# Prologue rework: x loaded and squared in halves, transposes of x moved to other PSUM banks, two low parts of the first weight quad computed on GpSimd

A Trainium2 kernel in raw Bass, reviewed for correctness before it was run.

## The reference

~~~python
import math
import jax, jax.numpy as jnp
from jax import lax
import numpy as np
D_MODEL = 1024
BATCH = 1
SEQ = 256
DEPTH = 1
ATTN_GROUPS = ((128, 1), (512, 4), (2048, 16))
N_ATTN_GROUPS = len(ATTN_GROUPS)
ATTN_HEADS = 8
ATTN_HEAD_DIM = D_MODEL // 16
ATTN_GROUP_WIDTH = ATTN_HEADS * ATTN_HEAD_DIM
ATTN_QKV_WIDTH = N_ATTN_GROUPS * ATTN_GROUP_WIDTH
RET_HEADS = 4
RET_KEY_DIM = D_MODEL // 8
RET_VALUE_DIM = 2 * RET_KEY_DIM
RET_QK_WIDTH = RET_HEADS * RET_KEY_DIM
RET_V_WIDTH = RET_HEADS * RET_VALUE_DIM
RET_CHUNK = 128
N_BRANCHES = 2
IN_SPLITS = (ATTN_QKV_WIDTH, ATTN_QKV_WIDTH, ATTN_QKV_WIDTH,
             RET_QK_WIDTH, RET_QK_WIDTH, RET_V_WIDTH, RET_V_WIDTH,
             D_MODEL, D_MODEL)
IN_WIDTH = sum(IN_SPLITS)
N_EXPERT_GROUPS = 4
EXPERTS_PER_GROUP = 8
N_EXPERTS = N_EXPERT_GROUPS * EXPERTS_PER_GROUP
TOP_K_IN_GROUP = 2
EXPERT_FF = D_MODEL // 2
EPS = 1e-6
kernel_name = "hybrid_dilated_attn_retention_hmoe_block"
def rms_norm(x, g):
    xf = x.astype(jnp.float32)
    y = xf * lax.rsqrt(jnp.mean(xf * xf, axis=-1, keepdims=True) + EPS)
    return (y * g.astype(jnp.float32)).astype(x.dtype)
def alibi_slopes(n):
    return jnp.exp2(-8.0 * jnp.arange(1, n + 1, dtype=jnp.float32) / n)
def dilated_window_attention(q, k, v, slopes, window, dilation):
    B, S, H, Dh = q.shape
    n_back = window // dilation
    blk = n_back
    L = S // dilation
    nb = -(-L // blk)
    Lp = nb * blk
    def to_blocks(t):
        t = t.reshape(B, L, dilation, H, Dh)
        t = jnp.pad(t, ((0, 0), (0, Lp - L), (0, 0), (0, 0), (0, 0)))
        t = t.reshape(B, nb, blk, dilation, H, Dh)
        return t.transpose(0, 3, 4, 1, 2, 5)
    def with_prev(t):
        prev = jnp.pad(t, ((0, 0), (0, 0), (0, 0), (1, 0), (0, 0), (0, 0)))[:, :, :, :-1]
        return jnp.concatenate([prev, t], axis=4)
    qb, kb, vb = to_blocks(q), to_blocks(k), to_blocks(v)
    kk, vv = with_prev(kb), with_prev(vb)
    s = jnp.einsum('brhnqc,brhnkc->brhnqk', qb, kk,
                   preferred_element_type=jnp.float32) * (Dh ** -0.5)
    qi = jnp.arange(blk)[:, None]
    kj = jnp.arange(2 * blk)[None, :]
    rel = qi + blk - kj
    blk_idx = jnp.arange(nb)[:, None, None]
    valid = (rel >= 0) & (rel <= n_back) & ((blk_idx > 0) | (kj >= blk))
    bias = -slopes[:, None, None, None] * (rel * dilation).astype(jnp.float32)
    s = jnp.where(valid, s + bias, -jnp.inf)
    m = jnp.max(s, axis=-1, keepdims=True)
    p = jnp.exp(s - m)
    den = jnp.sum(p, axis=-1, keepdims=True)
    o = jnp.einsum('brhnqk,brhnkc->brhnqc', p, vv.astype(jnp.float32)) / den
    lse = (m + jnp.log(den))[..., 0]
    o = o.transpose(0, 3, 4, 1, 2, 5).reshape(B, Lp, dilation, H, Dh)[:, :L]
    lse = lse.transpose(0, 3, 4, 1, 2).reshape(B, Lp, dilation, H)[:, :L]
    return o.reshape(B, S, H, Dh), lse.reshape(B, S, H)
def retention_chunkwise(q, k, v):
    B, S, H, Dk = q.shape
    Dv = v.shape[-1]
    C = RET_CHUNK
    nc = S // C
    log_g = jnp.log1p(-jnp.exp2(-5.0 - jnp.arange(H, dtype=jnp.float32)))
    pos = jnp.arange(C, dtype=jnp.float32)
    diff = pos[:, None] - pos[None, :]
    decay_in = jnp.where(diff >= 0, jnp.exp(log_g[:, None, None] * jnp.maximum(diff, 0.0)), 0.0)
    xi = jnp.exp(log_g[:, None] * (pos + 1.0))[..., None]
    zeta = jnp.exp(log_g[:, None] * (C - 1.0 - pos))[..., None]
    g_chunk = jnp.exp(log_g * C)[:, None, None]
    def chunks(t):
        return t.astype(jnp.float32).reshape(B, nc, C, H, t.shape[-1]).transpose(1, 0, 3, 2, 4)
    qc, kc, vc = chunks(q), chunks(k) * (Dk ** -0.5), chunks(v)
    def step(state, inp):
        qi, ki, vi = inp
        att = jnp.einsum('bhqd,bhkd->bhqk', qi, ki) * decay_in
        inner = jnp.einsum('bhqk,bhkv->bhqv', att, vi)
        cross = jnp.einsum('bhqd,bhdv->bhqv', qi, state) * xi
        state = g_chunk * state + jnp.einsum('bhkd,bhkv->bhdv', ki * zeta, vi)
        return state, inner + cross
    state0 = jnp.zeros((B, H, Dk, Dv), jnp.float32)
    _, y = lax.scan(step, state0, (qc, kc, vc))
    return y.transpose(1, 0, 3, 2, 4).reshape(B, S, H, Dv)
def hier_moe(h, w_gr, b_gr, w_er, b_er, w_gate, w_up, w_down):
    N = h.shape[0]
    g_prob = jax.nn.softmax((h @ w_gr + b_gr).astype(jnp.float32), axis=-1)
    g_val, g_idx = lax.top_k(g_prob, 1)
    g_onehot = jax.nn.one_hot(g_idx[:, 0], N_EXPERT_GROUPS, dtype=jnp.float32)
    e_logit = (h @ w_er + b_er).astype(jnp.float32).reshape(N, N_EXPERT_GROUPS, EXPERTS_PER_GROUP)
    e_sel = jnp.einsum('nge,ng->ne', e_logit, g_onehot)
    e_val, e_idx = lax.top_k(e_sel, TOP_K_IN_GROUP)
    e_w = jax.nn.softmax(e_val, axis=-1)
    e_gate = jnp.sum(e_w[..., None] * jax.nn.one_hot(e_idx, EXPERTS_PER_GROUP, dtype=jnp.float32), axis=1)
    gate = (g_val[:, 0:1] * g_onehot)[:, :, None] * e_gate[:, None, :]
    wg = w_gate.reshape(N_EXPERT_GROUPS, EXPERTS_PER_GROUP, D_MODEL, EXPERT_FF)
    wu = w_up.reshape(N_EXPERT_GROUPS, EXPERTS_PER_GROUP, D_MODEL, EXPERT_FF)
    wd = w_down.reshape(N_EXPERT_GROUPS, EXPERTS_PER_GROUP, EXPERT_FF, D_MODEL)
    y = jnp.zeros((N, D_MODEL), jnp.float32)
    for grp in range(N_EXPERT_GROUPS):
        a = jnp.einsum('nd,edf->enf', h, wg[grp])
        u = jnp.einsum('nd,edf->enf', h, wu[grp])
        hid = jax.nn.silu(a) * u * gate[:, grp].T[:, :, None]
        y = y + jnp.einsum('enf,efd->nd', hid, wd[grp])
    return y
def setup_inputs(seed: int = 0) -> dict:
    key = jax.random.key(seed)
    ks = jax.random.split(key, 16)
    f32 = jnp.float32
    nrm = lambda k, shape, fan_in: jax.random.normal(k, shape, f32) * (fan_in ** -0.5)
    gain = lambda k, shape: 1.0 + 0.01 * jax.random.normal(k, shape, f32)
    return {
        "x": jax.random.normal(ks[0], (BATCH, SEQ, D_MODEL), f32),
        "g_mix": gain(ks[1], (DEPTH, D_MODEL)),
        "w_in": nrm(ks[2], (DEPTH, D_MODEL, IN_WIDTH), D_MODEL),
        "w_attn_branch": nrm(ks[3], (DEPTH, ATTN_GROUP_WIDTH, D_MODEL), ATTN_GROUP_WIDTH),
        "w_ret_branch": nrm(ks[4], (DEPTH, RET_V_WIDTH, D_MODEL), RET_V_WIDTH),
        "w_out": nrm(ks[5], (DEPTH, D_MODEL, D_MODEL), D_MODEL),
        "g_ffn": gain(ks[6], (DEPTH, D_MODEL)),
        "w_group_router": nrm(ks[7], (DEPTH, D_MODEL, N_EXPERT_GROUPS), D_MODEL),
        "b_group_router": 0.01 * jax.random.normal(ks[8], (DEPTH, N_EXPERT_GROUPS), f32),
        "w_expert_router": nrm(ks[9], (DEPTH, D_MODEL, N_EXPERTS), D_MODEL),
        "b_expert_router": 0.01 * jax.random.normal(ks[10], (DEPTH, N_EXPERTS), f32),
        "w_gate": nrm(ks[11], (DEPTH, N_EXPERTS, D_MODEL, EXPERT_FF), D_MODEL),
        "w_up": nrm(ks[12], (DEPTH, N_EXPERTS, D_MODEL, EXPERT_FF), D_MODEL),
        "w_down": nrm(ks[13], (DEPTH, N_EXPERTS, EXPERT_FF, D_MODEL), EXPERT_FF),
        "g_final": gain(ks[14], (D_MODEL,)),
    }
def reference(x, g_mix, w_in, w_attn_branch, w_ret_branch, w_out, g_ffn,
              w_group_router, b_group_router, w_expert_router, b_expert_router,
              w_gate, w_up, w_down, g_final):
    B, S, D = x.shape
    slopes = alibi_slopes(ATTN_HEADS)
    split_at = np.cumsum(np.array(IN_SPLITS))[:-1].tolist()
    for layer in range(DEPTH):
        h = rms_norm(x, g_mix[layer])
        proj = h @ w_in[layer]
        qa, ka, va, qr, kr, vr, gr_swish, gate_a, gate_r = jnp.split(proj, split_at, axis=-1)
        qa = qa.reshape(B, S, N_ATTN_GROUPS, ATTN_HEADS, ATTN_HEAD_DIM)
        ka = ka.reshape(B, S, N_ATTN_GROUPS, ATTN_HEADS, ATTN_HEAD_DIM)
        va = va.reshape(B, S, N_ATTN_GROUPS, ATTN_HEADS, ATTN_HEAD_DIM)
        outs, lses = [], []
        for gi, (window, dilation) in enumerate(ATTN_GROUPS):
            o, l = dilated_window_attention(qa[:, :, gi], ka[:, :, gi], va[:, :, gi],
                                            slopes, window, dilation)
            outs.append(o)
            lses.append(l)
        mix_w = jax.nn.softmax(jnp.stack(lses, axis=0), axis=0)
        o_attn = jnp.einsum('gbsh,gbshc->bshc', mix_w, jnp.stack(outs, axis=0))
        o_attn = o_attn.reshape(B, S, ATTN_GROUP_WIDTH).astype(x.dtype)
        yr = retention_chunkwise(qr.reshape(B, S, RET_HEADS, RET_KEY_DIM),
                                 kr.reshape(B, S, RET_HEADS, RET_KEY_DIM),
                                 vr.reshape(B, S, RET_HEADS, RET_VALUE_DIM))
        mu = jnp.mean(yr, axis=-1, keepdims=True)
        var = jnp.mean(jnp.square(yr - mu), axis=-1, keepdims=True)
        yr = ((yr - mu) * lax.rsqrt(var + EPS)).reshape(B, S, RET_V_WIDTH)
        o_ret = (jax.nn.silu(gr_swish.astype(jnp.float32)) * yr).astype(x.dtype)
        merged = (jax.nn.sigmoid(gate_a) * (o_attn @ w_attn_branch[layer])
                  + jax.nn.sigmoid(gate_r) * (o_ret @ w_ret_branch[layer]))
        x = x + merged @ w_out[layer]
        h2 = rms_norm(x, g_ffn[layer]).reshape(B * S, D)
        y = hier_moe(h2, w_group_router[layer], b_group_router[layer],
                     w_expert_router[layer], b_expert_router[layer],
                     w_gate[layer], w_up[layer], w_down[layer])
        x = x + y.reshape(B, S, D).astype(x.dtype)
    return rms_norm(x, g_final)
_drawn_inputs = setup_inputs
def setup_inputs(seed=0):
    import zlib
    import numpy as np
    out = dict(_drawn_inputs(seed))
    spreads = {}
    factors = {'b_group_router': 3.907, 'b_expert_router': 8.0, 'g_final': 33.124, 'g_ffn': 3.133}
    for name, (base, spread) in spreads.items():
        noise = np.random.default_rng([zlib.crc32(name.encode()), seed]).standard_normal(out[name].shape)
        drawn = base * np.exp(spread * noise) if base else spread * noise
        out[name] = __import__('jax').numpy.asarray(drawn.astype(out[name].dtype))
    for name, factor in factors.items():
        out[name] = (out[name] * factor).astype(out[name].dtype)
    return out
~~~

## The kernel before

This version passed the check below.

Parts that the change does not touch are left out, as marked.

~~~python
from contextlib import ExitStack
import numpy as np
import concourse.bass as bass
from concourse import mybir
ALU = mybir.AluOpType
ACT = mybir.ActivationFunctionType
AX_X = mybir.AxisListType.X
F32 = mybir.dt.float32
F32R = mybir.dt.float32r
I32 = mybir.dt.int32
U32 = mybir.dt.uint32
BF16 = mybir.dt.bfloat16
P = 128
GROUPS = ((128, 1), (512, 4), (2048, 16))
HEADS = 8
HEAD_DIM = 64
RET_HEADS = 4
N_GROUPS = 4
PER_GROUP = 8
EPS = 1e-6
SLOTS = 32
TEAM = 4
MASKED = -1e30
# ... lines 24 to 30 left out
def hybrid_block(nc, x, g_mix, w_in, w_attn, w_ret, w_out, g_ffn, w_router, b_router,
                 w_gate, w_up, w_down, g_final, out):
    T, D = x.shape
    TT = T // P
    KT = D // P
    NG = len(GROUPS)
    AW = HEADS * HEAD_DIM
    RK = D // 8
    RV = 2 * RK
    E, _, FF = w_gate.shape
    FT = FF // P
    NP = E // TEAM
    PAIRS = HEADS // 2
    NR = N_GROUPS + E
    ROUNDS = T // SLOTS
    PASSES = ROUNDS * NP
    CH = 4
    HALF = D // 2
    assert TEAM * SLOTS == P
    assert TT == 2 and KT == 8 and RK == P and HALF == 512 and FT * P == 512 and E == N_GROUPS * PER_GROUP
    COL_Q, COL_K, COL_V = 0, NG * AW, 2 * NG * AW
    COL_RQ = 3 * NG * AW
    COL_RK = COL_RQ + RET_HEADS * RK
    COL_RV = COL_RK + RET_HEADS * RK
    COL_RG = COL_RV + RET_HEADS * RV
    COL_GA = COL_RG + RET_HEADS * RV
    COL_GR = COL_GA + D
# ... lines 58 to 69 left out
    with ExitStack() as ctx:
        def sb(name, shape, dt=F32):
            return ctx.enter_context(nc.sbuf_tensor(name, shape, dt))
        def sem(name):
            return ctx.enter_context(nc.semaphore(name))
        ps = ctx.enter_context(nc.psum_tensor("ps", [P, 8, 512], F32))
        RAW = 1024
# ... lines 77 to 118 left out
        UC = [NG * T, NG * P]
        work_at = -(-nc.sbuf_base // 32) * 32
        work = sb("work", [P, 4 * (UC[0] + UC[1])])
        def carve(at):
            def take(n):
                at[0] += n
# ... lines 125 to 184 left out
        gate = sb("gate", [P, TT, E])
        choice = sb("choice", [P, 2, TT, E], BF16)
        sel = sb("sel", [P, TT, E], BF16)
        sel_all = sb("sel_all", [P, E], BF16)
        pos = sb("pos", [P, TT, E])
        fuller = sb("fuller", [NP, 1])
        begun = sb("begun", [NP, ROUNDS])
        rounds = sb("rounds", [NP, 1], BF16)
        sched = sb("sched", [1, 2, NP], I32)
        order = sb("order", [1, 2, PASSES], I32)
        last_pass = sb("last_pass", [1, 1], I32)
        first_team = sb("first_team", [1, 1], I32)
        gatedT = sb("gatedT", [P, T])
        logitsT = gatedT[:, 0:P]
        started = nc.alloc_sbuf_tensor_at("started", [1, PASSES, NP], F32, offset=wr_at)[:, :, :]
        order_f = gatedT[0:1, 0:PASSES]
        begin_f = gatedT[0:1, PASSES:2 * PASSES]
        res = hn[:, :, :, :].rearrange("p a k q -> p a (k q)")
        s_x = [sem(f"s_x{t}") for t in range(TT)]
        s_gain = sem("s_gain")
        s_wr = sem("s_wr")
        s_gk = sem("s_gk")
        s_mix = sem("s_mix")
        dist_done, dil_done, bias_done = sem("dist_done"), sem("dil_done"), sem("bias_done")
        ones_done, spread_done, roots_psum, roots_ev, normed_done = (sem("ones_done"), sem("spread_done"), sem("roots_psum"),
                                                                     sem("roots_ev"), sem("normed_done"))
        wr_ready = sem("wr_ready")
        proj_done, x2_ev = sem("proj_done"), sem("x2_ev")
        raw_loaded = [sem(f"raw_loaded{s}") for s in range(CH)]
        hi_ready, lo_ready, chunk_used = sem("hi_ready"), sem("lo_ready"), sem("chunk_used")
        gate_loaded, up_loaded = sem("gate_loaded"), sem("up_loaded")
        down_loaded = sem("down_loaded")
        early = sem("early")
        order_chain, order_ready = sem("order_chain"), sem("order_ready")
        first_ready = sem("first_ready")
        s_out = sem("s_out")
        last_down = {f: sem(f"last_down{f}") for f in (1, 2)}
# ... lines 222 to 270 left out
        GI = D // 256
        Q_RET = 3 * PAIRS
        TWOS = RET_HEADS // 2
        Q_GATE = Q_RET + 3 * TWOS
        Q_ATTN = Q_GATE + GI
        Q_WRET = Q_ATTN + PAIRS // CH
        Q_OUT = Q_WRET + 2 * RET_HEADS // CH
        QUADS = Q_OUT + KT // CH
        W_A, W_R, W_G, W_B = 2 * NG * P, 4 * RV, 2 * 512, D
        def raw(s, n):
            return ring[:, 0, s * RAW:s * RAW + n]
        def parts(s, n, steps, in_place=False):
            both = (high_part[:, s, 0:n], low_part[:, s, 0:n]) if in_place else (split[:, s, 0, 0:n], split[:, s, 1, 0:n])
            return [one.rearrange("p (k n) -> p k n", k=steps) for one in both]
        def is_in_place(Q):
            return isinstance(Q, int) and Q >= Q_GATE
        slots = [ring[:, s, :] for s in range(6)] + [oRT_slot[:, :], mid[:, :], store[:, :], hT_slot[:, :],
                                                         spare[:, :]]
        MERGED = ((0, 1), (1, 2), (2, 4), (4, 6), (6, 8))
        G_AT, U_AT, D_AT = (3, 4, 5, 10), (7, 0, 1, 2), (8, 9, 6)
        def final_pass(eng):
            return eng.value_load(last_pass[0:1, 0:1], min_val=NP - 1, max_val=PASSES - 1)
        def bank(b, n=512):
            return ps[:, b, 0:n]
        def banks(b, n=1024):
            return ps[:, b:b + 2, :].rearrange("p b n -> p (b n)")[:, 0:n]
        def s_cols(u):
            return (banks(4, UC[0]), banks(2, UC[0]), bank(6, UC[1]), bank(7, UC[1]))[u]
        block = ctx.enter_context(nc.Block())
        @block.sync
        def _(sp):
            for t in range(TT):
                sp.dma_start(xs[:, t, :], x_v[:, t, :]).then_inc(s_x[t], 16)
            def load_quad(Q, piece, after_use=False, fill=(None,) * CH):
                for s in range(CH):
                    if after_use:
                        sp.wait_ge(chunk_used, CH * Q + s + 1 - CH)
                    elif not isinstance(Q, int) or Q > 0:
                        sp.wait_ge(lo_ready, CH * Q + s + 1 - CH)
                    for m in range(2):
                        if isinstance(Q, int) and Q >= Q_ATTN and m == 1:
                            sp.sem_inc(raw_loaded[s], 16)
                        else:
                            sp.dma_start(*piece(s, m)).then_inc(raw_loaded[s], 16)
                    if fill[s] is not None:
                        slot, view, i = fill[s]
                        quarter(slot, view[:, bass.ds(i * 1024, 1024)], i)
            def columns_of(view, n_parts, width, i):
                def piece(s, m):
                    dst = raw(s, 2 * n_parts * width).rearrange("p (k g n) -> p k g n", k=2, g=n_parts)
                    return dst[:, m], view[:, 2 * s + m, :, bass.ds(i * width, width)]
# ... lines 322 to 344 left out
            sp.dma_start(gain[:, :], g_final.partition_broadcast(P)).then_inc(s_gain, 16)
            def first_home(at, end):
                sp.dma_start(d3_home[:, at:end], wd_v[3][:, at:end]).then_inc(early, 16)
            for i in range(TWOS):
                load_quad(Q_RET + 3 * i, columns_of(qk_v, 2, 2 * RK, i))
# ... lines 350 to 355 left out
            def expert(view, p, j):
                e = TEAM * p + j
                return view[e] if isinstance(e, int) else view[bass.ds(e, 1)].rearrange("e p n -> (e p) n")
            def load_whole(p, view, at, js, loaded):
                for j in js:
                    sp.dma_start(slots[at[j]], expert(view, p, j)).then_inc(loaded, 16)
            load_quad(Q_GATE, columns_of(gates_v, 2, 256, 0))
            sp.wait_ge(chunk_used, CH * Q_GATE)
# ... lines 364 to 378 left out
            def load_tail(p):
                sp.dma_start(d3_tail, expert(wd_v, p, 3)[:, 2 * D:4 * D]).then_inc(down_loaded, 16)
            def load_ups_downs(p, done):
                sp.wait_ge(up_done, done)
                load_whole(p, wu_v, U_AT, range(TEAM), up_loaded)
                sp.wait_ge(down_done[1], done)
                load_whole(p, wd_v, D_AT, (0, 1, 2), down_loaded)
                sp.dma_start(d3_home[:, :], expert(wd_v, p, 3)[:, 0:2 * D]).then_inc(down_loaded, 16)
# ... lines 387 to 400 left out
            for k, end, done, count in ((0, 2, gate_part, 1), (2, 4, gate_part, 2), (4, KT, gate_done, 1)):
                sp.wait_ge(done, count)
                for j in range(TEAM):
                    words = slice(k * FF, end * FF)
# ... lines 405 to 421 left out
            sp.wait_ge(down_done[1], n_last)
            def last_piece(j, at, n_words, loaded):
                if j < 3:
                    to = slots[D_AT[j]][:, at:at + n_words]
                else:
                    to = d3_home[:, at:at + n_words] if at < 2 * D else d3_tail[:, at - 2 * D:at - 2 * D + n_words]
                sp.dma_start(to, expert(wd_v, q, j)[:, at:at + n_words]).then_inc(loaded, 16)
            for j in range(TEAM):
                last_piece(j, 0, 2 * D, last_down[1])
# ... lines 431 to 435 left out
            for t in range(TT):
                for h in range(2):
                    sp.wait_ge(fin[t], h + 1)
                    cols = slice(h * HALF, (h + 1) * HALF)
                    sp.dma_start(out_v[:, t, cols], res[:, t, cols]).then_inc(s_out, 16)
            sp.wait_ge(s_out, 16 * TT * 2)
        @block.gpsimd
        def _(pool):
            link, _n = chain(pool, pool_chain, 0)
            link(pool.memset(ident[:, :], 0.0))
            pool.affine_select(out=ident[:, :], in_=ident[:, :], compare_op=ALU.not_equal, fill=1.0, base=0,
                               pattern=[[-1, P]], channel_multiplier=1).then_inc(const_ready, 1)
            pool.memset(half_neg[:, :], -0.5).then_inc(const_ready, 1)
            def inv_root(n):
                for t in range(TT):
                    pool.wait_ge(ms_done, TT * n + t + 1)
                    pool.tensor_tensor(out=rstd[:, n, t:t + 1], in0=ms[:, n, t:t + 1], in1=half_neg[:, 0:1],
                                       op=ALU.pow).then_inc(rstd_done, 1)
            pool.iota(dist_i[:, :], pattern=[[1, T]], base=-P, channel_multiplier=-1).then_inc(const_ready, 1)
            pool.iota(dist, pattern=[[1, T]], base=-P, channel_multiplier=-1,
                      allow_small_or_imprecise_dtypes=True).then_inc(dist_done, 1)
# ... lines 457 to 461 left out
            pool.affine_select(out=before[:, :], in_=before[:, :], compare_op=ALU.is_gt, fill=0.0, base=0,
                               pattern=[[1, P]], channel_multiplier=-1).then_inc(const_ready, 1)
            pool.memset(ones[:, :], 1.0).then_inc(const_ready, 1)
            pool.iota(slot_ids[:, :], pattern=[[1, ROUNDS * SLOTS]], base=1, channel_multiplier=0,
                      allow_small_or_imprecise_dtypes=True).then_inc(const_ready, 1)
# ... lines 467 to 469 left out
                      allow_small_or_imprecise_dtypes=True).then_inc(const_ready, 1)
            link(pool.memset(ident_b[:, :], 0.0))
            pool.affine_select(out=ident_b[:, :], in_=ident_b[:, :], compare_op=ALU.not_equal, fill=1.0, base=0,
                               pattern=[[-1, NP]], channel_multiplier=1).then_inc(const_ready, 1)
            pool.wait_ge(const_ready, 2)
            inv_root(0)
            for g, (window, _dil) in enumerate(GROUPS):
                if g == 0:
                    pool.wait_ge(dist_done, 1)
                else:
                    pool.wait_ge(dil_done, g)
                ins = pool.affine_select(out=bias_t[:, g, :], in_=dist if g == 0 else bias_t[:, g, :], compare_op=ALU.is_ge,
                                         fill=MASKED, base=P, pattern=[[-1, T]], channel_multiplier=1)
                if window < T:
                    link(ins)
                    ins = pool.affine_select(out=bias_t[:, g, :], in_=bias_t[:, g, :], compare_op=ALU.is_ge, fill=MASKED,
                                             base=window - P, pattern=[[1, T]], channel_multiplier=-1)
                ins.then_inc(bias_done, 1)
            for i in range(TWOS):
                pool.wait_ge(rvar, i + 1)
                pool.tensor_tensor(out=rstdR[:, :], in0=meanvar[:, :, 1], in1=half_neg[:, :],
                                   op=ALU.pow).then_inc(rrstd, 1)
            inv_root(1)
            inv_root(2)
        @block.scalar
        def _(act):
            act.dma_start(mix_k[:, :], g_mix.rearrange("(p k) -> p k", k=KT)).then_inc(s_mix, 16)
            def high(Q, s, n):
                act.wait_ge(raw_loaded[s], 32 * Q + 32)
                if not isinstance(Q, int) or Q > 0:
                    act.wait_ge(chunk_used, CH * Q + s + 1 - CH)
                high_of = high_part[:, s, 0:n] if is_in_place(Q) else split[:, s, 0, 0:n]
                act.activation(high_of, raw(s, n), ACT.Copy).then_inc(hi_ready, 1)
            for t in range(TT):
                act.wait_ge(s_x[t], 16)
                if t > 0:
                    act.wait_ge(sq_done, t)
                act.activation(junk, xs[:, t, :], ACT.Square, accum_out=ss[:, 0, t:t + 1]).then_inc(sq_done, 1)
            def normed_high(m):
                act.wait_ge(normed_done, 2 * m + 2)
                act.activation(hT[:, 0, 2 * m:2 * m + 2, :], normed[:, 2 * m:2 * m + 2, :], ACT.Copy).then_inc(hT_act, 1)
            high(0, 0, W_A)
            act.wait_ge(roots_psum, 1)
            act.activation(roots, bank(4, T), ACT.Copy).then_inc(roots_ev, 1)
            for m in range(CH):
                normed_high(m)
                if m < CH - 1:
                    high(0, m + 1, W_A)
            def attention(i, n_next):
                for s in range(CH):
                    high(3 * i + 1, s, W_A)
                act.wait_ge(chunk_used, CH * (3 * i + 1))
                act.activation(qT.rearrange("p g t -> p (g t)"), banks(0, NG * T), ACT.Copy,
                               scale=float(HEAD_DIM) ** -0.5).then_inc(aq_ev, 1)
                for s in range(CH):
                    high(3 * i + 2, s, W_A)
                for u in range(4):
                    act.wait_ge(as_ready, 4 * i + u + 1)
                    act.activation(probs[u], probs[u], ACT.Exp, bias=negmax[:, u:u + 1],
                                   accum_out=den[:, u:u + 1]).then_inc(ap_ready, 1)
                high(3 * i + 3, 0, n_next)
                for n, u in enumerate((0, 1)):
                    act.wait_ge(apt_done, 4 * i + n + 1)
                    act.activation(probsT[u], s_cols(u), ACT.Copy).then_inc(apt_act, 1)
                for s in range(1, CH):
                    high(3 * i + 3, s, n_next)
                act.wait_ge(aoT_done, i + 1)
                at = slice(i, i + 1) if isinstance(i, int) else bass.ds(i, 1)
                act.activation(oAT[:, 0, at, :].rearrange("p a t -> p (a t)"), bank(4, T), ACT.Copy).then_inc(aoT_hi, 1)
            with act.Fori(0, PAIRS - 1) as i:
                attention(i, W_A)
# ... lines 541 to 589 left out
            def square_rows(t):
                act.wait_ge(sq_done, TT + t)
                act.wait_ge(x2_ev, 2 * t + 2)
                act.activation(hn[:, t, :, :].rearrange("p k q -> p (k q)"), x2[:, t, :], ACT.Square,
                               accum_out=ss[:, 1, t:t + 1]).then_inc(sq_done, 1)
            square_rows(0)
            for h in range(2):
# ... lines 597 to 604 left out
            for t in range(TT):
                act.wait_ge(d_route, 1)
                act.activation(ra[:, t, 0:N_GROUPS], ra[:, t, 0:N_GROUPS], ACT.Exp,
                               accum_out=r1[:, 2, t:t + 1]).then_inc(gexp, 1)
            act.wait_ge(d_route, 2)
            act.activation(r1[:, 6, :], r1[:, 5, :], ACT.Exp).then_inc(e2exp, 1)
            def one_pass(n):
# ... lines 612 to 615 left out
                for h in range(2):
                    act.wait_ge(down_done[h], n + 1)
                    act.activation(yS[:, h * HALF:(h + 1) * HALF], bank(2 + h), ACT.Copy).then_inc(yS_ev[h], 1)
            one_pass(0)
            act.wait_ge(sched_ready, 2)
            with act.Fori(1, final_pass(act) + 1) as n:
                one_pass(n)
            def square_half(h, t):
                ins = act.activation(junk[:, h * HALF:(h + 1) * HALF], bank(4 + 2 * t + h), ACT.Square,
                                     accum_out=ss[:, 3 - h, t:t + 1])
                return ins
            act.wait_ge(sq_done, 2 * TT)
            for t in range(TT):
                act.wait_ge(stream_half, t + 1)
# ... lines 630 to 632 left out
            for t in range(TT):
                act.wait_ge(stream_done, t + 1)
                if t > 0:
                    act.wait_ge(sq_done, 2 * TT + t)
                square_half(1, t).then_inc(sq_done, 1)
            act.wait_ge(rstd_done, 2 * TT + 1)
            for h in range(2):
                cols = slice(h * HALF, (h + 1) * HALF)
                act.wait_ge(weighed[0], h + 1)
                act.activation(res[:, 0, cols], res[:, 0, cols], ACT.Copy, scale=rstd[:, 2, 0:1]).then_inc(fin[0], 1)
        @block.vector
        def _(dve):
            link, _n = chain(dve, dve_chain, 0)
            def low(Q, s, n):
                dve.wait_ge(hi_ready, CH * Q + s + 1)
                if is_in_place(Q):
                    dve.tensor_tensor(low_part[:, s, 0:n], raw(s, n), high_part[:, s, 0:n].bitcast(F32),
                                      ALU.subtract).then_inc(lo_ready, 1)
                else:
                    dve.tensor_tensor(split[:, s, 1, 0:n], raw(s, n), split[:, s, 0, 0:n].bitcast(F32),
                                      ALU.subtract).then_inc(lo_ready, 1)
            def permuted(ap):
                return ap.rearrange("q (p k) -> q k p", k=KT)
            for j in range(2):
                link(dve.memset(slope[:, j:j + 1], 2.0 ** (-8.0 * (j + 1) / HEADS)))
            dve.sem_inc(aoT_lo, 1)
            dve.memset(all_ones, 1.0).then_inc(ones_done, 1)
            dve.wait_ge(const_ready, 3)
            dve.wait_ge(dist_done, 1)
            for g in range(1, NG):
                link(dve.tensor_single_scalar(resid_i, dist_i, GROUPS[g][1] - 1, ALU.bitwise_and))
                link(dve.tensor_copy(resid_f, resid_i))
                dve.scalar_tensor_tensor(bias_t[:, g, :], resid_f, MASKED, dist, ALU.mult, ALU.add).then_inc(dil_done, 1)
                dve.wait_ge(dil_done, g)
            for t in range(TT):
                dve.wait_ge(sq_done, t + 1)
                dve.tensor_scalar(ms[:, 0, t:t + 1], ss[:, 0, t:t + 1], 1.0 / D, EPS, ALU.mult, ALU.add).then_inc(ms_done, 1)
                dve.wait_ge(rstd_done, t + 1)
                dve.tensor_scalar(spread[:, t, :], ident[:, :], rstd[:, 0, t:t + 1], None, ALU.mult).then_inc(spread_done, 1)
            dve.wait_ge(s_mix, 16)
            low(0, 0, W_A)
            dve.wait_ge(roots_ev, 1)
            def norm_columns(m):
                dve.wait_ge(hT_psum, 3 if m < 2 else 4)
                for k in (2 * m, 2 * m + 1):
                    dve.scalar_tensor_tensor(normed[:, k, :], ps[:, k // 2, (k % 2) * T:(k % 2 + 1) * T], mix_k[:, k:k + 1],
                                             roots, ALU.mult, ALU.mult).then_inc(normed_done, 1)
            def normed_low(m):
                dve.wait_ge(hT_act, m + 1)
                dve.tensor_tensor(hT[:, 1, 2 * m:2 * m + 2, :], normed[:, 2 * m:2 * m + 2, :],
                                  hT[:, 0, 2 * m:2 * m + 2, :].bitcast(F32), ALU.subtract).then_inc(hT_dve, 1)
            norm_columns(0)
            norm_columns(1)
            normed_low(0)
            low(0, 1, W_A)
            normed_low(1)
            norm_columns(2)
            low(0, 2, W_A)
            normed_low(2)
            norm_columns(3)
            low(0, 3, W_A)
            normed_low(3)
            dve.wait_ge(bias_done, NG)
            def attention(i, n_next):
                for s in range(CH):
                    low(3 * i + 1, s, W_A)
                for s in range(CH):
                    if s == 2:
                        dve.wait_ge(chunk_used, CH * (3 * i + 2))
                        dve.tensor_copy(kT.rearrange("p g t -> p (g t)"), banks(2, NG * T)).then_inc(ak_ev, 1)
                    low(3 * i + 2, s, W_A)
                def normalise(u):
                    dve.wait_ge(ap_ready, 4 * i + u + 1)
                    dve.reciprocal(rden[:, u:u + 1], den[:, u:u + 1]).then_inc(ap_rden, 1)
                    dve.wait_ge(ap_rden, 4 * i + u + 1)
                    dve.tensor_scalar(probs[u], probs[u], rden[:, u:u + 1], None, ALU.mult).then_inc(ap_norm, 1)
                for u in range(4):
                    span = T if u < 2 else P
                    dve.wait_ge(as_done, 4 * i + u + 1)
                    dve.scalar_tensor_tensor(probs[u].rearrange("p (g s) -> p g s", g=NG),
                                             bias_t[:, :, T - span:T], slope[:, u % 2:u % 2 + 1],
                                             s_cols(u).rearrange("p (g s) -> p g s", g=NG),
                                             ALU.mult, ALU.add).then_inc(as_chain, 1)
                    dve.wait_ge(as_chain, 4 * i + u + 1)
                    dve.tensor_reduce(negmax[:, u:u + 1], probs[u], AX_X, ALU.max, negate=True).then_inc(as_ready, 1)
# ... lines 718 to 731 left out
                dve.tensor_tensor(oAT[:, 1, at, :].rearrange("p a t -> p (a t)"), bank(4, T),
                                  oAT[:, 0, at, :].bitcast(F32).rearrange("p a t -> p (a t)"),
                                  ALU.subtract).then_inc(aoT_lo, 1)
                dve.wait_ge(slope_chain, i + 1)
            with dve.Fori(0, PAIRS - 1) as i:
                attention(i, W_A)
            attention(PAIRS - 1, W_R)
            def turned_low(i):
                dve.wait_ge(roT_hi, i + 1)
                tiles = slice(4 * i, 4 * i + 4)
                dve.tensor_tensor(oRT[:, 1, tiles, :].rearrange("p a t -> p (a t)"), banks(4),
                                  oRT[:, 0, tiles, :].bitcast(F32).rearrange("p a t -> p (a t)"),
                                  ALU.subtract).then_inc(roT_lo, 1)
            for i in range(TWOS):
                n_next = W_R if i < TWOS - 1 else W_G
# ... lines 747 to 770 left out
                dve.wait_ge(r_aggr, 2 * TT * (i + 1))
                dve.tensor_scalar(meanvar[:, :, 1], meanvar[:, :, 1], EPS, None, ALU.add).then_inc(rvar, 1)
                low(Q_RET + 3 + 3 * i, 2, n_next)
                dve.wait_ge(rrstd, i + 1)
# ... lines 775 to 815 left out
            def add_branch(u):
                tiles = slice(*MERGED[u])
                dve.wait_ge(b_tmp, u + 1)
                dve.tensor_tensor(merged[:, tiles, :], merged[:, tiles, :], gateR[:, tiles, :], ALU.add).then_inc(b_sum, 1)
            def merged_low(u):
                tiles = slice(*MERGED[u])
                dve.wait_ge(b_hi, u + 1)
                dve.tensor_tensor(merged_lo[:, tiles, :], merged[:, tiles, :], merged_hi[:, tiles, :].bitcast(F32),
                                  ALU.subtract).then_inc(b_ready, 1)
            low(Q_OUT, 0, W_B)
            weigh_branch(0)
# ... lines 827 to 894 left out
            dve.wait_ge(choice_ready, 2)
            dve.tensor_tensor(sel[:, :, :], choice[:, 0, :, :], choice[:, 1, :, :], ALU.add).then_inc(sel_ready, 1)
            dve.wait_ge(sel_ready, 1)
            dve.wait_ge(pos_done, 1)
            pp = ps[:, 1, 0:TT * E].rearrange("p (a n) -> p a n", a=TT)
            dve.scalar_tensor_tensor(pos[:, :, :], pp, 1.0, sel[:, :, :], ALU.add, ALU.mult).then_inc(weighted, 1)
            dve.tensor_tensor(sel_all[:, :], sel[:, 0, :], sel[:, 1, :], ALU.add).then_inc(sel_ready, 1)
            dve.wait_ge(weighted, 1)
            def each(table, t, p):
                return table[:, t, bass.ds(TEAM * p, TEAM)].unsqueeze(2).to_broadcast([P, TEAM, SLOTS])
            def place_tokens(p, at):
                for t in range(TT):
                    dve.tensor_tensor(onehot[:, t, :].rearrange("p (j s) -> p j s", j=TEAM),
# ... lines 908 to 932 left out
            place_tokens(0, 0)
            dve.tensor_tensor(rga, gl, per_row(0, N_GROUPS), ALU.subtract).then_inc(d_route, 1)
            dve.tensor_tensor(r1[:, 5, :], top[:, :, 1], top[:, :, 0], ALU.subtract).then_inc(d_route, 1)
            dve.wait_ge(cnt_done, 1)
            link(dve.tensor_reduce(fuller[:, :], ps[0:NP, 2, 0:TEAM], AX_X, ALU.max))
# ... lines 938 to 954 left out
            dve.wait_ge(weighted, 2)
            dve.tensor_tensor(gate[:, :, :], oh1[:, :, :], oh2[:, :, :], ALU.add).then_inc(weighted, 1)
            evict_part(3)
            dve.wait_ge(weighted, 3)
# ... lines 959 to 962 left out
            dve.scalar_tensor_tensor(last_pass[:, :], ps[0:1, 3, NP - 1:NP], -1.0, sched[:, 1, NP - 1:NP],
                                     ALU.add, ALU.add).then_inc(sched_ready, 1)
            begins = sched[:, 1, :].unsqueeze(1).to_broadcast([1, PASSES, NP])
            order_link, _n = chain(dve, order_chain, 0)
            order_link(dve.tensor_tensor(started, slot_ids[0:1, 0:PASSES].unsqueeze(2).to_broadcast([1, PASSES, NP]),
                                         begins, ALU.is_gt))
            order_link(dve.tensor_reduce(order_f, started, AX_X, ALU.add))
            dve.tensor_scalar(order[:, 0, :], order_f, -1.0, None, ALU.add).then_inc(order_ready, 1)
            order_link(dve.tensor_tensor(started, started, begins, ALU.mult))
            order_link(dve.tensor_reduce(begin_f, started, AX_X, ALU.max))
# ... lines 973 to 984 left out
            def weigh(h, t):
                cols = slice(h * HALF, (h + 1) * HALF)
                dve.tensor_tensor(res[:, t, cols], bank(4 + 2 * t + h), gain[:, cols], ALU.mult).then_inc(weighed[t], 1)
            dve.wait_ge(s_gain, 16)
            for t in range(TT):
                dve.wait_ge(sq_half, t + 1)
                weigh(0, t)
                dve.tensor_scalar(ms[:, 3, t:t + 1], ss[:, 3, t:t + 1], 1.0 / D, EPS, ALU.mult, ALU.add).then_inc(ms_half, 1)
            for t in range(TT):
                dve.wait_ge(ms_half, t + 1)
                dve.wait_ge(sq_done, 2 * TT + t + 1)
                dve.scalar_tensor_tensor(ms[:, 2, t:t + 1], ss[:, 2, t:t + 1], 1.0 / D, ms[:, 3, t:t + 1],
                                         ALU.mult, ALU.add).then_inc(ms_done, 1)
                weigh(1, t)
            dve.wait_ge(rstd_done, 2 * TT + 2)
            for h in range(2):
                cols = slice(h * HALF, (h + 1) * HALF)
                dve.wait_ge(weighed[1], h + 1)
                dve.tensor_scalar(res[:, 1, cols], res[:, 1, cols], rstd[:, 2, 1:2], None, ALU.mult).then_inc(fin[1], 1)
        @block.tensor
        def _(pe):
            def mm(o, l, r, start, stop, shared=False):
                return pe.matmul(o, lhsT=l, rhs=r, start=start, stop=stop, skip_group_check=shared)
            def mm3(o, l, r, start):
                mm(o, l[0], r[0], start, False, True)
                mm(o, l[0], r[1], False, False, True)
                return mm(o, l[1], r[0], False, False, True)
            def unread(n):
                for _i in range(n):
                    mm(ps[:, 7, 0:P], ident[:, :], ident[:, :], True, True)
            def transpose_rows(t):
                pe.wait_ge(s_x[t], 16)
                rows_t = xs[:, t, :].rearrange("q (p k) -> q k p", k=KT)
                for k in range(KT):
                    at = (k % 2) * T + t * P
                    ins = pe.transpose(ps[:, k // 2, at:at + P], rows_t[:, k, :], ident[:, :])
                    if k in (3, 7):
                        ins.then_inc(hT_psum, 1)
            def quad(Q, n, steps, use, chunks=range(CH), in_place=False):
                for s in chunks:
                    pe.wait_ge(lo_ready, CH * Q + s + 1)
                    ins = use(s, parts(s, n, steps, in_place))
                    ins.then_inc(chunk_used, 1)
            def columns(n_tiles, b, w_words):
                def use(s, w):
                    for kk in range(2):
                        k = 2 * s + kk
                        for c in range(n_tiles):
                            o = ps[:, b + c // 2, (c % 2) * T:(c % 2 + 1) * T]
                            ins = mm3(o, [w[a][:, kk, c * P:(c + 1) * P] for a in range(2)],
                                      [hT[:, a, k, :] for a in range(2)], k == 0 and c % 2 == 0)
                    return ins
                return use
            def rows(outs, own_bank):
                def use(s, w, kks=range(2)):
                    for kk in kks:
                        k = 2 * s + kk
                        for t in range(TT):
                            ins = mm3(outs[t], [hT[:, a, k, t * P:(t + 1) * P] for a in range(2)],
                                      [w[a][:, kk, :] for a in range(2)], k == 0 and (own_bank or t == 0))
                    return ins
                return use
            pe.wait_ge(const_ready, 1)
            unread(6)
            transpose_rows(0)
            unread(2)
            transpose_rows(1)
            pe.wait_ge(ones_done, 1)
            for t in range(TT):
                pe.wait_ge(spread_done, t + 1)
                ins = mm(ps[:, 4, t * P:(t + 1) * P], all_ones, spread[:, t, :], True, True)
            ins.then_inc(roots_psum, 1)
            unread(8)
            pe.wait_ge(normed_done, 2)
            unread(10)
            with pe.Fori(0, PAIRS) as i:
                queries = columns(NG, 0, W_A)
                for s in range(CH):
                    pe.wait_ge(hT_dve, s + 1)
                    quad(3 * i, W_A, 2, queries, range(s, s + 1))
                quad(3 * i + 1, W_A, 2, columns(NG, 2, W_A))
                pe.wait_ge(aq_ev, i + 1)
                values = rows([bank(0, NG * P), bank(1, NG * P)], True)
                pe.wait_ge(lo_ready, CH * (3 * i + 2) + 1)
                values(0, parts(0, W_A, 2), range(1))
                pe.wait_ge(ak_ev, i + 1)
                pe.wait_ge(aoT_lo, i + 1)
                for t in (1, 0):
                    span = (t + 1) * P
                    for g in range(NG):
                        for j in range(2):
                            dims = slice(j * HEAD_DIM, (j + 1) * HEAD_DIM)
                            ins = mm(s_cols(2 * (1 - t) + j)[:, g * span:(g + 1) * span], qT[dims, g, t * P:(t + 1) * P],
                                     kT[dims, g, 0:span], True, True)
                            if g == NG - 1:
                                ins.then_inc(as_done, 1)
                values(0, parts(0, W_A, 2), range(1, 2)).then_inc(chunk_used, 1)
                quad(3 * i + 2, W_A, 2, values, range(1, CH))
                for u in range(4):
# ... lines 1084 to 1134 left out
            with pe.Fori(1, GI // 2) as i:
                for m in range(2):
                    pe.wait_ge(g_ready, 4 * i - 2 + 2 * m)
                    quad(Q_GATE + m + 2 * i, W_G, 2, columns(4, 2 * m, W_G), in_place=True)
            def branch(outs_from, c0, tile_of, oT, n_c, done):
                def use(s, w):
                    c = c0 + s
                    for j in range(KT):
# ... lines 1143 to 1145 left out
                        if c == n_c - 1 and j % 2 == 1 and j < KT - 1:
                            ins.then_inc(done, 1)
                    return ins
                return use
# ... lines 1150 to 1187 left out
            pe.wait_ge(logitsT_ev, 1)
            pe.transpose(ps[:, 1, 0:P], logitsT, ident[:, :]).then_inc(logits_done, 1)
            def begin_sum(t, h):
                mm(ps[:, 4 + 2 * t + h, :], ident[:, :], x2[:, t, h * HALF:(h + 1) * HALF], True, False, True)
# ... lines 1192 to 1302 left out
_OUT = (1, 256, 1024)
def kernel(x, g_mix, w_in, w_attn_branch, w_ret_branch, w_out, g_ffn, w_group_router, b_group_router,
# ... lines 1305 to 1324 left out
    aps = {n: nc.dram_tensor(f"in_{n}", arrays[f"in_{n}"].shape, mybir.dt.from_np(arrays[f"in_{n}"].dtype),
                             kind="ExternalInput").ap() for n in given}
    out = nc.dram_tensor("out_0", _OUT[1:], F32, kind="ExternalOutput").ap()
# ... lines 1328 to 1331 left out
~~~

## The change

The change shortens the start of the block, before the first projection matmuls. Each row tile of x arrives in two half-width DMAs, so ScalarE can square the first half while the second is in flight, and VectorE adds the two partial mean squares. The transposes of x go to banks 2, 3, 5 and 6, which leaves banks 0 and 1 free so the query projection can start after the first two normalised column tiles. GpSimd computes the low parts of chunks 1 and 2 of quad 0, and VectorE passes their completion on through `lo_ready`.

~~~diff
--- before.py
+++ after.py
@@ -199,9 +199,10 @@
         started = nc.alloc_sbuf_tensor_at("started", [1, PASSES, NP], F32, offset=wr_at)[:, :, :]
         order_f = gatedT[0:1, 0:PASSES]
         begin_f = gatedT[0:1, PASSES:2 * PASSES]
         res = hn[:, :, :, :].rearrange("p a k q -> p a (k q)")
-        s_x = [sem(f"s_x{t}") for t in range(TT)]
+        s_x = [[sem(f"s_x{t}{h}") for h in range(2)] for t in range(TT)]
+        sq_begin, ms_begin, lo_pool = sem("sq_begin"), sem("ms_begin"), sem("lo_pool")
         s_gain = sem("s_gain")
         s_wr = sem("s_wr")
         s_gk = sem("s_gk")
         s_mix = sem("s_mix")
@@ -285,8 +286,9 @@
         def is_in_place(Q):
             return isinstance(Q, int) and Q >= Q_GATE
         slots = [ring[:, s, :] for s in range(6)] + [oRT_slot[:, :], mid[:, :], store[:, :], hT_slot[:, :],
                                                          spare[:, :]]
+        X_BANK = (2, 3, 5, 6)
         MERGED = ((0, 1), (1, 2), (2, 4), (4, 6), (6, 8))
         G_AT, U_AT, D_AT = (3, 4, 5, 10), (7, 0, 1, 2), (8, 9, 6)
         def final_pass(eng):
             return eng.value_load(last_pass[0:1, 0:1], min_val=NP - 1, max_val=PASSES - 1)
@@ -299,9 +301,11 @@
         block = ctx.enter_context(nc.Block())
         @block.sync
         def _(sp):
             for t in range(TT):
-                sp.dma_start(xs[:, t, :], x_v[:, t, :]).then_inc(s_x[t], 16)
+                for h in range(2):
+                    cols = slice(h * HALF, (h + 1) * HALF)
+                    sp.dma_start(xs[:, t, cols], x_v[:, t, cols]).then_inc(s_x[t][h], 16)
             def load_quad(Q, piece, after_use=False, fill=(None,) * CH):
                 for s in range(CH):
                     if after_use:
                         sp.wait_ge(chunk_used, CH * Q + s + 1 - CH)
@@ -484,8 +488,12 @@
                     link(ins)
                     ins = pool.affine_select(out=bias_t[:, g, :], in_=bias_t[:, g, :], compare_op=ALU.is_ge, fill=MASKED,
                                              base=window - P, pattern=[[1, T]], channel_multiplier=-1)
                 ins.then_inc(bias_done, 1)
+            for s in (1, 2):
+                pool.wait_ge(hi_ready, s + 1)
+                pool.tensor_tensor(out=split[:, s, 1, 0:W_A], in0=raw(s, W_A), in1=split[:, s, 0, 0:W_A].bitcast(F32),
+                                   op=ALU.subtract).then_inc(lo_pool, 1)
             for i in range(TWOS):
                 pool.wait_ge(rvar, i + 1)
                 pool.tensor_tensor(out=rstdR[:, :], in0=meanvar[:, :, 1], in1=half_neg[:, :],
                                    op=ALU.pow).then_inc(rrstd, 1)
@@ -500,22 +508,28 @@
                     act.wait_ge(chunk_used, CH * Q + s + 1 - CH)
                 high_of = high_part[:, s, 0:n] if is_in_place(Q) else split[:, s, 0, 0:n]
                 act.activation(high_of, raw(s, n), ACT.Copy).then_inc(hi_ready, 1)
             for t in range(TT):
-                act.wait_ge(s_x[t], 16)
-                if t > 0:
-                    act.wait_ge(sq_done, t)
-                act.activation(junk, xs[:, t, :], ACT.Square, accum_out=ss[:, 0, t:t + 1]).then_inc(sq_done, 1)
+                for h, (part, done) in enumerate(((3, sq_begin), (0, sq_done))):
+                    act.wait_ge(s_x[t][h], 16)
+                    if t > 0:
+                        act.wait_ge(done, t)
+                    cols = slice(h * HALF, (h + 1) * HALF)
+                    act.activation(junk[:, cols], xs[:, t, cols], ACT.Square,
+                                   accum_out=ss[:, part, t:t + 1]).then_inc(done, 1)
             def normed_high(m):
                 act.wait_ge(normed_done, 2 * m + 2)
                 act.activation(hT[:, 0, 2 * m:2 * m + 2, :], normed[:, 2 * m:2 * m + 2, :], ACT.Copy).then_inc(hT_act, 1)
             high(0, 0, W_A)
             act.wait_ge(roots_psum, 1)
             act.activation(roots, bank(4, T), ACT.Copy).then_inc(roots_ev, 1)
-            for m in range(CH):
-                normed_high(m)
-                if m < CH - 1:
-                    high(0, m + 1, W_A)
+            normed_high(0)
+            high(0, 1, W_A)
+            high(0, 2, W_A)
+            normed_high(1)
+            normed_high(2)
+            high(0, 3, W_A)
+            normed_high(3)
             def attention(i, n_next):
                 for s in range(CH):
                     high(3 * i + 1, s, W_A)
                 act.wait_ge(chunk_used, CH * (3 * i + 1))
@@ -664,33 +678,40 @@
                 link(dve.tensor_copy(resid_f, resid_i))
                 dve.scalar_tensor_tensor(bias_t[:, g, :], resid_f, MASKED, dist, ALU.mult, ALU.add).then_inc(dil_done, 1)
                 dve.wait_ge(dil_done, g)
             for t in range(TT):
+                dve.wait_ge(sq_begin, t + 1)
+                dve.tensor_scalar(ms[:, 3, t:t + 1], ss[:, 3, t:t + 1], 1.0 / D, EPS, ALU.mult, ALU.add).then_inc(ms_begin, 1)
+                dve.wait_ge(ms_begin, t + 1)
                 dve.wait_ge(sq_done, t + 1)
-                dve.tensor_scalar(ms[:, 0, t:t + 1], ss[:, 0, t:t + 1], 1.0 / D, EPS, ALU.mult, ALU.add).then_inc(ms_done, 1)
+                dve.scalar_tensor_tensor(ms[:, 0, t:t + 1], ss[:, 0, t:t + 1], 1.0 / D, ms[:, 3, t:t + 1],
+                                         ALU.mult, ALU.add).then_inc(ms_done, 1)
                 dve.wait_ge(rstd_done, t + 1)
                 dve.tensor_scalar(spread[:, t, :], ident[:, :], rstd[:, 0, t:t + 1], None, ALU.mult).then_inc(spread_done, 1)
             dve.wait_ge(s_mix, 16)
-            low(0, 0, W_A)
             dve.wait_ge(roots_ev, 1)
             def norm_columns(m):
                 dve.wait_ge(hT_psum, 3 if m < 2 else 4)
                 for k in (2 * m, 2 * m + 1):
-                    dve.scalar_tensor_tensor(normed[:, k, :], ps[:, k // 2, (k % 2) * T:(k % 2 + 1) * T], mix_k[:, k:k + 1],
-                                             roots, ALU.mult, ALU.mult).then_inc(normed_done, 1)
+                    dve.scalar_tensor_tensor(normed[:, k, :], ps[:, X_BANK[m], (k % 2) * T:(k % 2 + 1) * T],
+                                             mix_k[:, k:k + 1], roots, ALU.mult, ALU.mult).then_inc(normed_done, 1)
             def normed_low(m):
                 dve.wait_ge(hT_act, m + 1)
                 dve.tensor_tensor(hT[:, 1, 2 * m:2 * m + 2, :], normed[:, 2 * m:2 * m + 2, :],
                                   hT[:, 0, 2 * m:2 * m + 2, :].bitcast(F32), ALU.subtract).then_inc(hT_dve, 1)
+            def low_of_pool(s):
+                dve.wait_ge(lo_pool, s)
+                dve.sem_inc(lo_ready, 1)
             norm_columns(0)
+            low(0, 0, W_A)
+            normed_low(0)
             norm_columns(1)
-            normed_low(0)
-            low(0, 1, W_A)
+            low_of_pool(1)
+            norm_columns(2)
             normed_low(1)
-            norm_columns(2)
-            low(0, 2, W_A)
+            norm_columns(3)
+            low_of_pool(2)
             normed_low(2)
-            norm_columns(3)
             low(0, 3, W_A)
             normed_low(3)
             dve.wait_ge(bias_done, NG)
             def attention(i, n_next):
@@ -1012,13 +1033,14 @@
             def unread(n):
                 for _i in range(n):
                     mm(ps[:, 7, 0:P], ident[:, :], ident[:, :], True, True)
             def transpose_rows(t):
-                pe.wait_ge(s_x[t], 16)
+                for h in range(2):
+                    pe.wait_ge(s_x[t][h], 16)
                 rows_t = xs[:, t, :].rearrange("q (p k) -> q k p", k=KT)
                 for k in range(KT):
                     at = (k % 2) * T + t * P
-                    ins = pe.transpose(ps[:, k // 2, at:at + P], rows_t[:, k, :], ident[:, :])
+                    ins = pe.transpose(ps[:, X_BANK[k // 2], at:at + P], rows_t[:, k, :], ident[:, :])
                     if k in (3, 7):
                         ins.then_inc(hT_psum, 1)
             def quad(Q, n, steps, use, chunks=range(CH), in_place=False):
                 for s in chunks:
@@ -1053,11 +1075,11 @@
             for t in range(TT):
                 pe.wait_ge(spread_done, t + 1)
                 ins = mm(ps[:, 4, t * P:(t + 1) * P], all_ones, spread[:, t, :], True, True)
             ins.then_inc(roots_psum, 1)
-            unread(8)
+            unread(6)
             pe.wait_ge(normed_done, 2)
-            unread(10)
+            unread(5)
             with pe.Fori(0, PAIRS) as i:
                 queries = columns(NG, 0, W_A)
                 for s in range(CH):
                     pe.wait_ge(hT_dve, s + 1)
~~~

## The check

The check is the build for the chip, then a run in the instruction-level simulator with its race detector on. The run must end, and the outputs must be finite and agree with the reference within bounds. The ways it can end:

A. it passes
B. a data race: two accesses to the same memory (SBUF, PSUM or DRAM) that nothing orders, a PSUM bank conflict among them
C. a semaphore race: a wait that different increments can meet, or an increment or clear that is not ordered with a wait and can change what the wait sees
D. deadlock or hang: instructions wait on each other for ever, whether the build finds the cycle, the simulator stops, or the run times out
E. NaN or inf turns up in an output or on the way
F. wrong values: finite, but they differ from the reference by more than the check allows
G. a read of memory that was never written or still holds another tile's data, or an access out of bounds
H. the build refuses the kernel: no space, an operand or instruction that the hardware rules do not allow, or a check of the builder such as low-precision accumulation
I. the chip stops the program with an error

## The review, before the run

**`lo_ready`, the riskiest place.** Its increments on VectorE are now `low(0,0)` on completion, `dve.sem_inc(lo_ready, 1)` twice, then `low(0,3)` on completion. The count after quad 0 is still 4, in chunk order, so `CH * Q + s + 1` holds for every later quad.

The doubt is the first `sem_inc`. It follows `dve.wait_ge(lo_pool, 1)`, and no wait names the completion of `low(0,0)`. The Trainium skill's PSUM page says an increment on a sequencer instruction is no completion signal for earlier engine work. If the detector separates VectorE's sequencer from its datapath, `lo_ready >= 1` in PE and SP could be met by either increment.

In time the order is safe. `low(0,0)` is followed by `normed_low(0)` and two `norm_columns(1)` instructions. The relay also needs `high(0,1)` on ScalarE and a 768-element subtract on GpSimd. If the detector takes one engine's increments in program order, as it already did for consecutive `low` calls, this is clean. The existing `dve.sem_inc(aoT_lo, 1)` shows the call is accepted, but there it comes before the engine increments rather than after one.

**`split` and `raw` for chunks 1 and 2.**
- GpSimd waits `hi_ready >= 2` and `>= 3`, and ScalarE issues `high(0,0..3)` in order.
- GpSimd's write reaches PE through `lo_pool`, the VectorE wait, `lo_ready` and PE's wait.
- SP overwrites `raw(s)` for quad 1 at `lo_ready >= s+1`, after GpSimd's read.
- ScalarE's `high(1,s)` waits `chunk_used >= s+1`, so it follows both GpSimd's read and PE's use. `low(1,s)` follows that through `hi_ready`.

**PSUM banks.**
- Transposes write banks 2, 3, 5 and 6, roots use bank 4, and `unread` uses bank 7.
- Queries use `columns(NG, 0, W_A)`, that is banks 0 and 1, which VectorE no longer reads. So `hT_dve >= 1` may come before `norm_columns(1)` without harm.
- Keys reuse banks 2 and 3 only after PE has waited `hT_dve >= 4`, which follows all four `norm_columns`. Scores in 4/5, 2/3, 6 and 7 come later still.
- `hT_psum >= 3` means tile 1's k=3 is done, covering banks 2 and 3. A count of 4 covers banks 5 and 6.
- Banks 0 and 1 start with `k == 0 and c % 2 == 0`, which clears the bank. The untouched second half then overwrites.

**Deadlock.** Walked as follows:
- `norm_columns(0)` gives `normed_done` 2, which lets `normed_high(0)` run, then `high(0,1)` and `high(0,2)`.
- `normed_low(0)` and `norm_columns(1)` run without GpSimd. `low_of_pool(1)` needs only `high(0,1)`.
- `normed_high(1)` needs 4, `normed_high(2)` needs 6 and `normed_high(3)` needs 8. Each is supplied before VectorE waits on the matching `hT_act`.
- `low(0,3)` needs `high(0,3)`, which follows `normed_high(2)`.
- GpSimd's earlier waits on `ms_done` and `dil_done` are met before VectorE waits on `lo_pool`. No cycle.

**Squares.**
- `sq_done` still rises once per tile, to 2, so the later waits from `TT` upwards keep their meaning.
- `junk` halves are disjoint, and each is rewritten only after `act.wait_ge(done, t)`.
- `ms[:, 3]` holds the first half's sum/D + EPS, and `ms[:, 0]` adds the second half's sum/D. EPS enters once, and `ms_begin` orders the read.
- `ss` and `ms` row 3 exist, since the final norm uses them. That reuse comes far later.

**x halves.** PE waits on both `s_x[t][h]`, and ScalarE on all four, before the `sq_done` that VectorE sees. An omitted line still using `s_x[t]` as a semaphore would break the build; none is visible.

**Rules and numerics.** GpSimd touches only SBUF in the subtract. Operands match the VectorE form, including `.bitcast(F32)`, and the fp32 subtraction is the same. Writing the `split` dtype from GpSimd is new here, a small build risk. aside, five more semaphores add little.

The place deserving least trust is `low_of_pool(1)` directly behind an unwaited `low(0,0)`.

A 0.63, B 0.07, C 0.18, D 0.02, E 0.01, F 0.02, G 0.02, H 0.04, I 0.01
Forecast: A

## The result

The version failed with a semaphore race.

~~~text
SemaphoreRace: DVE (I-1383) increments semaphore 127:lo_ready from 1 to 2 and is not ordered after SP (I-76)'s wait for it >= 1, which can be met by DVE (I-1376) (incremented it to 1) and also by this update: on hardware the wait may pass after either.
~~~

## The repair

A later version passed the same check. Against the failing version:

~~~diff
--- before.py
+++ after.py
@@ -694,18 +694,19 @@
                 for k in (2 * m, 2 * m + 1):
                     dve.scalar_tensor_tensor(normed[:, k, :], ps[:, X_BANK[m], (k % 2) * T:(k % 2 + 1) * T],
                                              mix_k[:, k:k + 1], roots, ALU.mult, ALU.mult).then_inc(normed_done, 1)
             def normed_low(m):
                 dve.wait_ge(hT_act, m + 1)
                 dve.tensor_tensor(hT[:, 1, 2 * m:2 * m + 2, :], normed[:, 2 * m:2 * m + 2, :],
                                   hT[:, 0, 2 * m:2 * m + 2, :].bitcast(F32), ALU.subtract).then_inc(hT_dve, 1)
             def low_of_pool(s):
                 dve.wait_ge(lo_pool, s)
+                dve.wait_ge(lo_ready, s)
                 dve.sem_inc(lo_ready, 1)
             norm_columns(0)
             low(0, 0, W_A)
             normed_low(0)
             norm_columns(1)
             low_of_pool(1)
             norm_columns(2)
             normed_low(1)
             norm_columns(3)
~~~

## Why

**The fault.** `low_of_pool` raises `lo_ready` with an instruction that does not wait for the increment before it:

- `dve.wait_ge(lo_pool, s)`
- `dve.sem_inc(lo_ready, 1)`

The first increment of `lo_ready` comes from `low(0, 0, W_A)`, whose subtract carries `.then_inc(lo_ready, 1)`. That one arrives when the subtract completes on VectorE's datapath. `sem_inc` is a semaphore operation that the sequencer executes itself. The Trainium skill's PSUM page says that the sequencer waits only for earlier instructions to be dispatched, not for them to complete.

**Matching the message.** Take one number per call in code order, starting from the subtract of `low(0, 0, W_A)` as I-1376.

- `normed_low(0)` takes 1377 (wait) and 1378.
- `norm_columns(1)` takes 1379 (wait), 1380 and 1381.
- `low_of_pool(1)` takes 1382 (wait) and 1383, its `sem_inc`.

So I-1383 is the first relay increment, which fits "from 1 to 2". SP's wait is `sp.wait_ge(lo_ready, CH * Q + s + 1 - CH)`. With CH = 4 its value is 1 for Q = 1, s = 0, which is the reload of raw slot 0 for quad 1.

**Why nothing orders the two increments.**
- `lo_pool` reaches 1 after GpSimd's subtract, which needs `hi_ready >= 2`.
- That needs `high(0, 1, W_A)`, which ScalarE issues after `normed_high(0)`. This in turn waits for `norm_columns(0)`, which VectorE issues before `low(0, 0, W_A)`.
- The waits in `normed_low(0)` and `norm_columns(1)` are on `hT_act` and `hT_psum`.

None of these semaphores reports that `low(0, 0, W_A)` has finished. The relay could therefore bring `lo_ready` to 1 by itself. SP would pass and load over `raw(0, ...)` while the subtract may still read it. PE's first `pe.wait_ge(lo_ready, CH * Q + s + 1)` can likewise be met by either increment, but PE has by then waited for `hT_dve >= 1`, which `normed_low(0)`, issued after `low(0, 0, W_A)` on VectorE, gives on completion. The message names only SP.

In the version before, all four increments of quad 0 were completions of VectorE subtracts on one in-order engine, and that version passed.

**The repair.** One line is added: `dve.wait_ge(lo_ready, s)`. For s = 1 VectorE holds the relay until `lo_ready` is 1. Only the completion of `low(0, 0, W_A)` can have done that, because the relay itself comes afterwards. A wait for 1 in SP or PE then always implies that the first low part is written and its input has been read.

This is a cure and not only a way to quiet the check: it adds the missing completion wait. It does not place the increment after SP's wait. Since the repaired version passed, ordering the two increments with each other was enough.

The rest of the change stayed as it was and passed with the repair: the halves of x, the moved transpose banks, the split mean square, GpSimd's subtracts and the fewer `unread` matmuls. None of these is part of the fault.

**Not settled.** For s = 2 the same line waits for 2, which the sequencer's own earlier `sem_inc` supplies. Whether that wait was needed, or the one for s = 1 would do, was not run. The detector's exact rule is inferred from one failure and two passes.

## On a chip

It could do harm: the skill's PSUM page says that an increment by a sequencer-only instruction can fire while earlier engine work is in flight, so SP could overwrite `raw(0, ...)` too early. The relay first waits for two ScalarE copies and a GpSimd subtract that start only after `norm_columns(0)`, so in practice `low(0, 0, W_A)` has probably finished; no chip run is shown.

## The review in hindsight

The review named the cause. It said that, if the detector separates VectorE's sequencer from its datapath, `lo_ready >= 1` in PE and SP "could be met by either increment", cited the rule about sequencer increments, and called this the place deserving least trust. It still chose A and gave C 0.18.

The step that went wrong was: "If the detector takes one engine's increments in program order, as it already did for consecutive `low` calls, this is clean." The consecutive `low` calls were all engine instructions that increment on completion. They are no precedent for a `sem_inc` behind one of them.

"In time the order is safe" argued from durations and from instructions lying in between, but none of those makes the relay wait for `low(0,0)`. The review's own deadlock walk says "`low_of_pool(1)` needs only `high(0,1)`", which already shows that the relay has no path from `low(0,0)`. Together with the rule about sequencer increments, that pointed to C before any run.

The count of increments, the bank reuse and the absence of a deadlock were judged rightly: the repaired version kept all of that and passed.

## What to carry to other kernels

When an engine's own completion increments on a semaphore are mixed with a bare `sem_inc` on the same semaphore and some wait names less than their total, check that the `sem_inc` comes behind a wait or an explicit drain that covers the earlier completion, such as a wait for the previous count. Issue order on one engine does not put a sequencer increment after the completion of earlier datapath work. A right total is not enough: for each wait value, ask whether a later increment could arrive first, and trace waits rather than durations to answer.
